# A change to a kernel

A Trainium2 kernel in Tile. Each change is traced through the code before it is run; then its result is given, and at the end why.

## The inputs

From the reference program:

~~~python
D_MODEL = 1024
BATCH = 1
SEQ = 512
DEPTH = 1
HG_HEADS = 4
HG_HD = 128
HG_WIDTH = HG_HEADS * HG_HD
HG_CHUNK = 64
NSA_HEADS = 8
NSA_KV_HEADS = 2
NSA_HD = 64
NSA_GROUP = NSA_HEADS // NSA_KV_HEADS
NSA_WIDTH = NSA_HEADS * NSA_HD
NSA_KV_WIDTH = NSA_KV_HEADS * NSA_HD
N_BRANCH = 3
CMP_BLOCK = 32
CMP_STRIDE = 16
CMP_HIDDEN = 256
SLC_BLOCK = 64
SLC_TOPK = 16
SLC_Q_CHUNK = 64
WIN = 512
WIN_Q_BLOCK = 128
MIX_WIDTH = HG_WIDTH + NSA_WIDTH
ROPE_DIM = NSA_HD // 4
ROPE_THETA = 500000.0
D_FF = 2816
CONV_W = 3
EPS = 1e-6
NEG = -1e30
IN_SIZES = [HG_WIDTH] * 4 + [NSA_WIDTH] + [NSA_KV_WIDTH] * 6 + [N_BRANCH * NSA_HEADS]
IN_COLS = sum(IN_SIZES)
kernel_name = "hymba_hgrn2_nsa_convffn_adaln"
_drawn_inputs = setup_inputs
def setup_inputs(seed: int = 0) -> dict:
    key = jax.random.key(seed)
    ks = jax.random.split(key, 24)
    f32 = jnp.float32
    def nrm(k, shape, s):
        return jax.random.normal(k, shape, f32) * s
    return {
        "x": nrm(ks[0], (BATCH, SEQ, D_MODEL), 1.0),
        "c": nrm(ks[1], (BATCH, D_MODEL), 1.0),
        "positions": (jnp.arange(SEQ, dtype=jnp.int32)[None]
                      + jax.random.randint(ks[2], (BATCH, 1), 0, 4096, dtype=jnp.int32)),
        "w_ada": nrm(ks[3], (DEPTH, D_MODEL, 6 * D_MODEL), D_MODEL ** -0.5),
        "b_ada": nrm(ks[4], (DEPTH, 6 * D_MODEL), 0.02),
        "norm1_g": 1.0 + nrm(ks[5], (DEPTH, D_MODEL), 0.02),
        "w_in": nrm(ks[6], (DEPTH, D_MODEL, IN_COLS), D_MODEL ** -0.5),
        "lb_logits": nrm(ks[7], (DEPTH + 1, HG_WIDTH), 1.0),
        "hg_norm_g": 1.0 + nrm(ks[8], (DEPTH, HG_HD), 0.02),
        "q_norm_g": 1.0 + nrm(ks[9], (DEPTH, NSA_HD), 0.02),
        "k_norm_g": 1.0 + nrm(ks[10], (DEPTH, N_BRANCH, NSA_HD), 0.02),
        "pe_cmp": nrm(ks[11], (DEPTH, 2, CMP_BLOCK, NSA_HD), 0.02),
        "w_cmp1": nrm(ks[12], (DEPTH, 2, CMP_BLOCK * NSA_HD, CMP_HIDDEN), (CMP_BLOCK * NSA_HD) ** -0.5),
        "w_cmp2": nrm(ks[13], (DEPTH, 2, CMP_HIDDEN, NSA_HD), CMP_HIDDEN ** -0.5),
        "w_out": nrm(ks[14], (DEPTH, MIX_WIDTH, D_MODEL), MIX_WIDTH ** -0.5),
        "norm2_g": 1.0 + nrm(ks[15], (DEPTH, D_MODEL), 0.02),
        "w_up": nrm(ks[16], (DEPTH, D_MODEL, 2 * D_FF), D_MODEL ** -0.5),
        "conv_w": nrm(ks[17], (DEPTH, CONV_W, 2 * D_FF), CONV_W ** -0.5),
        "conv_b": nrm(ks[18], (DEPTH, 2 * D_FF), 0.02),
        "w_down": nrm(ks[19], (DEPTH, D_FF, D_MODEL), D_FF ** -0.5),
    }
def setup_inputs(seed=0):
    import zlib
    import numpy as np
    out = dict(_drawn_inputs(seed))
    spreads = {}
    factors = {'norm1_g': 6.484,
     'hg_norm_g': 8.0,
     'q_norm_g': 8.0,
     'k_norm_g': 8.0,
     'pe_cmp': 64.0,
     'norm2_g': 17.031,
     'conv_b': 19.956}
    for name, (base, spread) in spreads.items():
        noise = np.random.default_rng([zlib.crc32(name.encode()), seed]).standard_normal(out[name].shape)
        drawn = base * np.exp(spread * noise) if base else spread * noise
        out[name] = __import__('jax').numpy.asarray(drawn.astype(out[name].dtype))
    for name, factor in factors.items():
        out[name] = (out[name] * factor).astype(out[name].dtype)
    return out
~~~

## The kernel

This version passes the check below. Parts that the changes do not touch are left out, as marked.

~~~python
from contextlib import ExitStack
import numpy as np
import concourse.bass as bass
import concourse.tile as tile
from concourse import mybir
from concourse._compat import with_exitstack
F32 = mybir.dt.float32
F32R = mybir.dt.float32r
BF16 = mybir.dt.bfloat16
I32 = mybir.dt.int32
AF = mybir.ActivationFunctionType
ALU = mybir.AluOpType
AX = mybir.AxisListType
PSUM = bass.MemoryType.PSUM
P = 128
T = 512
NT = T // P
D = 1024
KT = D // P
FF = 2816
NFF = FF // P
EPS = 1e-6
NEG = -1e30
HD = 64
NCMP = 31
LEVELS = (1, 2, 4, 8, 16, 32, 64)
C_IDENT = 0
C_LMASK = 128
C_CMASK = C_LMASK + 64 * len(LEVELS)
C_CAUS = C_CMASK + NT * 32
C_BLK = C_CAUS + P
C_INV = C_BLK + 4
C_ANY = C_INV + 8
C_COLS = C_ANY + NT
ROPE_INV = [1.0, 0.1939227432012558, 0.03760603070259094, 0.007292664609849453,
# ... lines 36 to 54 left out
    return c
@with_exitstack
def hybrid_layer_kernel(ctx: ExitStack, tc: tile.TileContext, d: dict, out: bass.AP, dbg=None):
    nc = tc.nc
    ve, sc, gp, pe, sp = nc.vector, nc.scalar, nc.gpsimd, nc.tensor, nc.sync
    cst = ctx.enter_context(tc.tile_pool(name="cst", bufs=1))
    gran = ctx.enter_context(tc.tile_pool(name="gran", bufs=32))
    wp = ctx.enter_context(tc.tile_pool(name="wp", bufs=2))
    tp = ctx.enter_context(tc.tile_pool(name="tp", bufs=2))
    sm = ctx.enter_context(tc.tile_pool(name="sm", bufs=4))
    psum = ctx.enter_context(tc.tile_pool(name="psum", bufs=8, space=PSUM))
    ctx.enter_context(tc.manual_schedule())
    uid = [0]
    def nm(s):
        uid[0] += 1
        return f"{s}_{uid[0]}"
    def G(shape, dt=F32, s="g"):
        return gran.tile([P] + list(shape), dt, tag="g", name=nm(s))
    def PS(s="ps"):
        return psum.tile([P, 512], F32, tag="b", name=nm(s))
    def TMP(shape, dt=F32, tag="tmp"):
        n = 1
        for a in shape[1:]:
            n *= a
        if n > 256:
            return tp.tile(shape, dt, tag="t2", name=nm(tag), bufs=8)
        return tp.tile(shape, dt, tag="t1", name=nm(tag), bufs=4)
    def SM(shape, tag, dt=F32):
        return sm.tile(shape, dt, tag=tag, name=nm(tag))
    def f32(ap):
        return ap.bitcast(F32)
    def split(hi, lo, src, eng=None):
        sc.copy(hi, src)
        (eng or ve).tensor_tensor(lo, src, f32(hi), ALU.subtract)
    def mm3(o, ah, al, bh, bl, start, stop):
        pe.matmul(o, ah, bh, start=start, stop=False, skip_group_check=True)
        pe.matmul(o, ah, bl, start=False, stop=False, skip_group_check=True)
        pe.matmul(o, al, bh, start=False, stop=stop, skip_group_check=True)
    def dump(name, ap):
        if dbg is not None:
            o = nc.dram_tensor("dbg_" + name, ap.shape, F32, kind="ExternalOutput").ap()
            sp.dma_start(o, f32(ap))
            dbg.append(name)
    def emit(*streams):
        st = [[0, max(n, 1), g] for g, n in streams]
        while st:
            e = min(st, key=lambda e: e[0] / e[1])
            e[0] += 1
            try:
                next(e[2])
            except StopIteration:
                st.remove(e)
    def chain(*gens):
        for g in gens:
            yield from g
    x_view = d["x"].rearrange("b (i p) c -> p (b i) c", p=P)
    ada_view = d["w_ada"].rearrange("b (k p) c -> p (b k) c", p=P)
    win_view = d["w_in"].rearrange("b (k p) c -> p (b k) c", p=P)
    wo_view = d["w_out"].rearrange("b (k p) c -> p (b k) c", p=P)
    wu_view = d["w_up"].rearrange("b (k p) c -> p (b k) c", p=P)
    wd_view = d["w_down"].rearrange("b (k p) c -> p (b k) c", p=P)
    w1_view = d["w_cmp1"].rearrange("b v (m p) c -> p (b v) m c", p=P)
    out_view = out.rearrange("b (i p) c -> p (b i) c", p=P)
    def load(name, shape, *pieces):
        return name, shape, pieces
    def cols256(name, view, col, k0=0, nk=KT):
        return load(name, [nk, 256], (slice(None), view[:, k0:k0 + nk, col:col + 256]))
    loads = [load("q0", [4, 512], (slice(None), win_view[:, 0:4, 2048:2560])),
             load("q4", [4, 512], (slice(None), win_view[:, 4:8, 2048:2560])),
             cols256("ks", win_view, 2816), cols256("kw", win_view, 3072)]
    loads.append(cols256("hq0", win_view, 0))
    for k0 in (0, 4):
        loads.append(load(f"a{k0}", [4, 280], ((slice(None), slice(None), slice(0, 256)),
                                               win_view[:, k0:k0 + 4, 2560:2816]),
                          ((slice(None), slice(None), slice(256, 280)), win_view[:, k0:k0 + 4, 3328:3352])))
    loads += [cols256("hf1", win_view, 768), cols256("hq1", win_view, 256)]
    loads += [load(f"w1{m}", [2, 4, 256], *[((slice(None), b), w1_view[:, b, 4 * m:4 * m + 4, :])
                                            for b in range(2)]) for m in range(4)]
    loads += [cols256(f"hv{p}", win_view, 1024 + 256 * p) for p in range(2)]
    loads += [cols256(f"hg{p}", win_view, 1536 + 256 * p) for p in range(2)]
    loads += [cols256(f"on{q}", wo_view, 256 * q, 4, 4) for q in range(4)]
    loads += [load(f"oh{r}", [2, D], (slice(None), wo_view[:, 2 * r:2 * r + 2])) for r in range(2)]
    for f in range(NFF):
        loads.append(load(f"up{f}", [2, KT, P], *[((slice(None), s), wu_view[:, :, s * FF + f * P:s * FF + (f + 1) * P])
                                                  for s in range(2)]))
    for half in range(2):
        for k0 in range(0, NFF, 4):
            nk = min(4, NFF - k0)
            loads.append(load(f"dn{half}_{k0}", [nk, 512],
                              (slice(None), wd_view[:, k0:k0 + nk, half * 512:half * 512 + 512])))
    issued = []
    def issue():
        if len(issued) < len(loads):
            name, shape, pieces = loads[len(issued)]
            raw = wp.tile([P] + shape, F32, tag="raw", name=nm("raw"))
            for sl, src in pieces:
                sp.dma_start(raw[sl], src)
            issued.append(raw)
    taken = [0]
    def take(name):
        i = taken[0]
        assert loads[i][0] == name, (loads[i][0], name)
        while len(issued) < min(i + 2, len(loads)):
            issue()
        taken[0] += 1
        return issued[i]
    def parts(raw, eng=None):
        hi = wp.tile(list(raw.shape), F32R, tag="whi", name=nm("whi"))
        lo = wp.tile(list(raw.shape), F32R, tag="wlo", name=nm("wlo"))
        split(hi, lo, raw, eng)
        return hi, lo
    ahead = []
    def piece():
        name, _, _ = loads[taken[0] - 1] if ahead_raw else loads[taken[0]]
        if not ahead_raw:
            raw = take(name)
            if name.startswith(("hq", "hf")):
                ahead_raw.extend(raw[:, :, j * P:(j + 1) * P] for j in range(2))
            elif name.startswith("up"):
                ahead_raw.extend(raw[:, s] for s in range(2))
            elif raw.shape[1] == 4 and raw.shape[2] == 256:
                ahead_raw.append(raw)
            else:
                n = raw.shape[1] // 2 if raw.shape[2] == 256 else 2
                ahead_raw.extend(raw[:, a:a + n] for a in range(0, raw.shape[1], n))
        second = name.startswith("up") and len(ahead_raw) == 1
        ahead.append(parts(ahead_raw.pop(0), gp if second else None))
    ahead_raw = []
    def next_parts(more=True):
        if not ahead:
            piece()
        w = ahead.pop(0)
        if more:
            piece()
        return w
    crow = cst.tile([8, P], F32, name="crow")
    sp.dma_start(crow, d["c"].rearrange("b (k p) -> (b k) p", p=P))
    cb = cst.tile([P, C_COLS], F32, name="cb")
    sc.dma_start(cb, d["consts"])
    ident = cb[:, C_IDENT:C_IDENT + P]
    vrow = cst.tile([72, P], F32, name="vrow")
    sc.dma_start(vrow[0:48], d["b_ada"].rearrange("b (k p) -> (b k) p", p=P))
    sc.dma_start(vrow[48:56], d["norm1_g"].rearrange("b (k p) -> (b k) p", p=P))
    sc.dma_start(vrow[56:64], d["norm2_g"].rearrange("b (k p) -> (b k) p", p=P))
    sc.dma_start(vrow[64:72], d["lb_logits"].rearrange("b (k p) -> (b k) p", p=P))
    ada = []
    def load_ada():
        k = len(ada)
        r = []
        for s in range(2):
            t = G([KT, P], s="ada")
            sp.dma_start(t, ada_view[:, :, s * D + k * P:s * D + (k + 1) * P])
            r.append(t)
        ada.append(r)
    load_ada()
    xs = []
    for i in range(NT):
        xi = G([D], s="x")
        sp.dma_start(xi, x_view[:, i, :])
        xs.append(xi)
    raw_f = []
    def load_f():
        r = len(raw_f)
        t = G([4, 256], s="rawf")
        sp.dma_start(t, win_view[:, 4 * r:4 * r + 4, 512:768])
        raw_f.append(t)
    issue()
    load_f()
# ... lines 223 to 226 left out
    posi = cst.tile([P, NT], I32, name="posi")
    sp.dma_start(posi, d["positions"].rearrange("b (i p) -> p (b i)", p=P))
    gains = cst.tile([P, 4, HD], F32, name="gains")
    sp.dma_start(gains[:, 0], d["q_norm_g"][0].partition_broadcast(P))
    sp.dma_start(gains[:, 1:4], d["k_norm_g"][0].partition_broadcast(P))
    ones = cst.tile([P, P], F32, name="ones")
    ve.memset(ones, 1.0)
    mhalf = cst.tile([P, 16], F32, name="mhalf")
# ... lines 235 to 237 left out
    csig = cst.tile([P, 8], F32, name="csig")
    sc.activation(csig, vps[:, 0:8], AF.Tanh, scale=0.5)
    cs = cst.tile([P, 8], F32, name="cs")
# ... lines 241 to 243 left out
    vt = cst.tile([P, 72], F32, name="vt")
    ve.tensor_copy(vt, vps[:, 8:80])
    bsc1 = cst.tile([P, 8], F32, name="bsc1")
    ve.tensor_scalar(bsc1, vt[:, 8:16], 1.0, None, ALU.add)
    ss1 = cst.tile([P, NT], F32, name="ss1")
    rs1 = cst.tile([P, NT], F32, name="rs1")
    def rstd(o, s, scale, eps):
        n = s.shape[-1]
        ve.tensor_scalar(o, s, scale, eps, ALU.mult, ALU.add)
        gp.tensor_tensor(o, o, mhalf[:, 0:n], ALU.pow)
    xnT = [G([2, T], s="xnT") for _ in range(4)]
    def xn_flip(i):
        for half in range(2):
            ps = PS()
            for k in range(4):
                kk = half * 4 + k
                pe.transpose(ps[:, k * P:(k + 1) * P], xs[i][:, kk * P:(kk + 1) * P], ident)
            for e in range(2):
                src = ps[:, e * 256:e * 256 + 256].rearrange("p (k t) -> p k t", k=2)
                ve.tensor_copy(xnT[2 * half + e][:, :, i * P:(i + 1) * P], src)
    a1 = cst.tile([P, 8], F32, name="a1")
    sh1 = cst.tile([P, 8], F32, name="sh1")
    hT = []
    def ada_dve(k):
        raw = ada[k][1]
        for j in range(6):
            c = cs[:, j:j + 1]
            if j < 2:
                ve.tensor_scalar(raw[:, j], raw[:, j], c, None, ALU.mult)
            else:
                ve.scalar_tensor_tensor(raw[:, j % 2], raw[:, j], c, raw[:, j % 2], ALU.mult, ALU.add)
        raw = ada[k][0]
# ... lines 276 to 279 left out
    def ada_pe(k, adc):
        raw = ada[k][0]
        if k == 0:
            for j in range(KT):
                pe.matmul(adc[:, 0:1], raw[:, j], cs[:, j:j + 1], start=(j == 0), stop=(j == KT - 1))
        else:
            for j in range(2):
                pe.matmul(adc[:, 0:1], raw[:, j], ones[:, 0:1], start=(j == 0), stop=(j == 1))
        raw = ada[k][1]
        for j in (6, 7):
            pe.matmul(adc[:, 1:2], raw[:, j], cs[:, j:j + 1], start=(j == 6), stop=False)
        for j in range(2):
            pe.matmul(adc[:, 1:2], raw[:, j], ones[:, 0:1], start=False, stop=(j == 1))
    def h_tile(k, adc):
        ve.tensor_tensor(sh1[:, k:k + 1], adc[:, 0:1], vt[:, k:k + 1], ALU.add)
        ve.scalar_tensor_tensor(a1[:, k:k + 1], adc[:, 1:2], bsc1[:, k:k + 1], vt[:, 48 + k:49 + k],
                                ALU.add, ALU.mult)
        h = G([2, T], F32R, s="hT")
        xk = xnT[k // 2][:, k % 2]
        sc.activation(xk, xk, AF.Identity, bias=sh1[:, k:k + 1], scale=a1[:, k:k + 1])
        split(h[:, 0], h[:, 1], xk)
        hT.append(h)
    def first_weights(k):
        if k % 4 == 0:
            rq[0] = take(f"q{k}") if k else issued[0]
            if k == 0:
                taken[0] = 1
        w = G([2, 512], F32R, s="wq")
        split(w[:, 0], w[:, 1], rq[0][:, k % 4])
        if k % 2 == 0:
            wf[0] = G([2, 2, 256], F32R, s="wf")
            split(wf[0][:, 0], wf[0][:, 1], raw_f[k // 4][:, k % 4:k % 4 + 2])
        return w, wf[0]
# ... lines 313 to 353 left out
    identr = cst.tile([P, P], F32R, name="identr")
    identb = cst.tile([P, P], BF16, name="identb")
    causb = cst.tile([P, P], BF16, name="causb")
# ... lines 357 to 359 left out
    bsc2 = cst.tile([P, 8], F32, name="bsc2")
    ve.tensor_scalar(bsc2, vt[:, 32:40], 1.0, None, ALU.add)
    lbv = cst.tile([P, 4], F32, name="lbv")
    ve.tensor_tensor(lbv, vt[:, 64:68], vt[:, 68:72], ALU.subtract)
    sc.activation(lbv, lbv, AF.Tanh, scale=0.5)
    fc1 = cst.tile([P, 4], F32, name="fc1")
    ve.tensor_scalar(fc1, lbv, 0.25, 0.75, ALU.mult, ALU.add)
    fc2 = cst.tile([P, 4], F32, name="fc2")
    ve.tensor_scalar(fc2, lbv, -0.25, 0.25, ALU.mult, ALU.add)
    fc2n = cst.tile([P, 4], F32, name="fc2n")
    ve.tensor_scalar(fc2n, fc2, -1.0, None, ALU.mult)
    def proj_tok(res, more=True):
        a = [PS("pt") for _ in range(2)]
        for r in range(2):
            hi, lo = next_parts(more or r == 0)
            for i in range(NT):
                sl = slice(i * P, (i + 1) * P)
                o = a[i // 2][:, i % 2 * 256:i % 2 * 256 + 256]
                for kk in range(4):
                    k = 4 * r + kk
                    mm3(o, hT[k][:, 0, sl], hT[k][:, 1, sl], hi[:, kk], lo[:, kk],
                        k == 0 and i % 2 == 0, k == KT - 1)
                if r == 1 and i % 2:
                    res(i // 2, a[i // 2])
                yield
    def proj_T(res, more=True):
        for j in range(2):
            a = PS("pT")
            hi, lo = next_parts(more or j == 0)
            for k in range(KT):
                mm3(a, hi[:, k], lo[:, k], hT[k][:, 0], hT[k][:, 1], k == 0, k == KT - 1)
                if k % 2 == 1:
                    if k == KT - 1:
                        res(j, a)
                    yield
    sn = cst.tile([P, NT, 8], F32, name="sn")
    co = cst.tile([P, NT, 8], F32, name="co")
    ctab = G([NT, 4, HD], s="ctab")
    stab = cst.tile([P, NT, 4, 16], F32, name="stab")
    hgg = cst.tile([P, P], F32, name="hgg")
    sp.dma_start(hgg, d["hg_norm_g"][0].partition_broadcast(P))
    def rope_tables():
# ... lines 402 to 404 left out
        posf = cst.tile([P, NT], F32, name="posf")
        ve.tensor_copy(posf, posi)
        ang = cst.tile([P, NT, 8], F32, name="ang")
        ve.tensor_tensor(ang, posf.unsqueeze(2).to_broadcast([P, NT, 8]),
                         cb[:, C_INV:C_INV + 8].unsqueeze(1).to_broadcast([P, NT, 8]), ALU.mult)
        rnd = cst.tile([P, NT, 8], F32, name="rnd")
        MAGIC = 12582912.0
# ... lines 412 to 414 left out
        for bits in (11, 11, 11):
            e = np.floor(np.log2(abs(rest)))
            q = 2.0 ** (e - bits + 1)
            v = np.floor(rest / q) * q
            pieces.append(float(v))
            rest -= v
        pieces.append(float(np.float32(rest)))
        for m in (2048.0, 1.0):
            ve.tensor_scalar(rnd, ang, float(np.float32(1.0 / (two_pi * m))), MAGIC, ALU.mult, ALU.add)
# ... lines 424 to 442 left out
    def prep(u):
# ... lines 444 to 453 left out
        if n1 is not None:
# ... lines 455 to 465 left out
            for a in range(t1):
# ... lines 467 to 469 left out
                ve.tensor_tensor(dst[:, a, :, :, 0:16], dst[:, a, :, :, 0:16],
                                 rt[:, a].unsqueeze(2).to_broadcast([P, g1, dup, 16]), ALU.add)
            n1.append(dst)
        cur = None
        if u is not None:
# ... lines 475 to 479 left out
        pend[:] = [cur, n1, n2]
    def preps(*units):
        for u in units:
            prep(u)
            yield
    HG = [[None] * 3 for _ in range(2)]
    def hg_forget(pr, j, a):
        h = 2 * pr + j
        if j == 0:
            HG[pr][0] = G([2, T], s="hgT")
            HG[pr][1] = G([2, T], s="hgK")
        th = TMP([P, T])
        sc.activation(th, a, AF.Tanh, scale=0.5)
        ve.tensor_scalar(HG[pr][0][:, j], th, fc2[:, h:h + 1], fc1[:, h:h + 1], ALU.mult, ALU.add)
        ve.tensor_scalar(HG[pr][1][:, j], th, fc2n[:, h:h + 1], fc2[:, h:h + 1], ALU.mult, ALU.add)
    def hg_query(pr, j, a):
        if j == 0:
            HG[pr][2] = G([2, T], s="hgQ")
        th = TMP([P, T])
        sc.activation(th, a, AF.Tanh, scale=0.5)
        ve.scalar_tensor_tensor(HG[pr][2][:, j], th, 1.0, a, ALU.add, ALU.mult)
    for j in range(2):
        hg_forget(0, j, accf[j])
    QS = []
    def q_unit(i):
        def split_q(n):
            qr = n[2][:, 0, :, 0]
            qhl = G([8, 2, HD], F32R, s="qhl")
            split(qhl[:, :, 0, :], qhl[:, :, 1, :], qr)
            n.append(qhl)
        def flip_q(n):
            qs = G([8, P], F32R, s="qs")
            for half in range(2):
                ps = PS()
                for h in range(4):
                    pe.matmul(ps[:, h * P:(h + 1) * P], n[3][:, half * 4 + h].rearrange("p a e -> p (a e)"),
                              identr, start=True, stop=True)
                sc.copy(qs[:, half * 4:half * 4 + 4], ps.rearrange("p (h t) -> p h t", h=4))
            QS.append(qs)
        return accq[i].rearrange("p (a h e) -> p a h e", a=1, e=HD), i, 0, 1, split_q, flip_q
    KK = {}
    VV = G([NT, 2, 2, HD], s="VV")
    kva = {}
    def kv_unit(b, hb):
        a = kva[b, hb].rearrange("p (i kv g e) -> p i kv g e", i=2, kv=2, g=2)
        def copy_v(n):
            sc.copy(VV[:, 2 * hb:2 * hb + 2, b], a[:, :, 1])
            if not KK:
                for g in range(2):
                    for e in range(2):
                        KK[g, e] = G([NT, 2, P], F32R, s="KK")
        def flip_k(n):
            kd = n[2]
            ps = PS()
            for g in range(2):
                for t in range(2):
                    pe.transpose(ps[:, (2 * g + t) * P:(2 * g + t + 1) * P],
                                 kd[:, t, g].rearrange("p a e -> p (a e)"), ident)
            sl = slice(2 * hb, 2 * hb + 2)
            for g in range(2):
                split(KK[g, 0][:, sl, b], KK[g, 1][:, sl, b],
                      ps[:, g * 256:g * 256 + 256].rearrange("p (t n) -> p t n", t=2))
        return a[:, :, 0], 2 * hb, 2 + b, 2, copy_v, flip_k
    gates = cst.tile([P, NT, 24], F32, name="gates")
    kv2 = G([2, 2, 256], s="kv2")
    acca = []
    def proj_a():
        acca.extend(PS("acca") for _ in range(NT))
        for a in range(0, KT, 2):
            hi, lo = next_parts()
            for b in range(2):
                k = a + b
                for i in range(NT):
                    sl = slice(i * P, (i + 1) * P)
                    mm3(acca[i][:, 0:280], hT[k][:, 0, sl], hT[k][:, 1, sl], hi[:, b], lo[:, b],
                        k == 0, k == KT - 1)
                yield
    def a_unit(i):
        def copy_vg(n):
            th = SM([P, 24], "gth")
            sc.activation(th, acca[i][:, 256:280], AF.Tanh, scale=0.5)
            ve.tensor_scalar(gates[:, i], th, 0.5, 0.5, ALU.mult, ALU.add)
            vd = TMP([P, 2, 2, HD], tag="vd")
            sc.copy(vd, acca[i][:, P:2 * P].rearrange("p (g e) -> p g e", e=HD).unsqueeze(2)
                    .to_broadcast([P, 2, 2, HD]))
            n.append(vd)
        def flip_kv(n):
            ps = PS()
            for b in range(2):
                for g in range(2):
                    q = b * 2 + g
                    src = n[3][:, g] if b else n[2][:, 0, g]
                    pe.transpose(ps[:, q * P:(q + 1) * P], src.rearrange("p a e -> p (a e)"), ident)
            pv = ps.rearrange("p (q u two) -> p q u two", q=4, two=2)
            kv = kv2.rearrange("p b g u -> p (b g) u")
            ve.tensor_copy(kv[0:64, :, i * 64:(i + 1) * 64], pv[0:64, :, :, 0])
            sc.copy(kv[64:128, :, i * 64:(i + 1) * 64], pv[64:128, :, :, 1])
        return acca[i][:, 0:P].rearrange("p (a g e) -> p a g e", a=1, e=HD), i, 1, 2, copy_vg, flip_kv
    def put(dct, key):
        def f(hb, a):
            dct[key, hb] = a
        return f
# ... lines 582 to 586 left out
    for r in range(2):
        sp.dma_start(w2[:, :, r], w2_view[:, 0])
    sp.dma_start(w2[:, :, 2], w2_view[:, 1])
    pet = cst.tile([P, 32], F32, name="pet")
    KC = cst.tile([P, 2, 2, 32], F32R, name="KC")
    BD = cst.tile([P, 2, 4, HD], F32, name="BD")
    FL = []
    cps = []
    def cmp_flat():
        ps = PS()
        pe.transpose(ps[:, 0:32], perow, ident[0:32, 0:32])
        ve.tensor_copy(pet, ps[:, 0:32])
        for b in range(2):
            f = G([16, 2, 32], s="flat")
            gp.memset(f[:, :, :, 31:32], 0.0)
            for g in range(2):
                for m2 in range(2):
                    src = kv2[:, b, g, 8 * m2:8 * m2 + 248].rearrange("p (n m) -> p m n", m=8)
                    (gp if g else ve).tensor_tensor(f[:, 8 * m2:8 * m2 + 8, g, 0:31], src,
                                                    pet[:, b * 16 + 8 * m2:b * 16 + 8 * m2 + 8].unsqueeze(2)
                                                    .to_broadcast([P, 8, 31]), ALU.add)
            FL.append(f)
        cps.append(PS("cps"))
    def cmp_hidden(mq):
        w1 = take(f"w1{mq}")
        for m in range(4):
            for b in range(2):
                mm = 4 * mq + m
                pe.matmul(cps[0][64 * b:64 * b + 64, 0:256], FL[b][:, mm].rearrange("p g n -> p (g n)"),
                          w1[:, b, m], start=(mm == 0), stop=(mm == 15))
            yield
    def cmp_out():
        cth = TMP([P, 256], tag="cth")
        sc.activation(cth, cps[0][:, 0:256], AF.Tanh, scale=0.5)
        chs = TMP([P, 256], tag="chs")
        ve.scalar_tensor_tensor(chs, cth, 1.0, cps[0][:, 0:256], ALU.add, ALU.mult)
        yield
        ps = PS()
        for k in range(2):
            pe.transpose(ps[:, k * P:(k + 1) * P], chs[:, k * P:(k + 1) * P], ident)
        chT = TMP([P, 2, 64], tag="chT")
        chV = TMP([P, 2, 2, 4, 32], tag="chV")
        pv = ps[:, 0:256].rearrange("p (k b g n) -> p k b g n", k=2, b=2, g=2)
        ve.tensor_scalar(chT.rearrange("p k (g n) -> p k g n", g=2), pv[:, :, 0], 0.5, None, ALU.mult)
        for k in range(2):
            for g in range(2):
                ve.tensor_scalar(chV[:, k, g], pv[:, k, 1, g].unsqueeze(1).to_broadcast([P, 4, 32]), 0.5,
                                 None, ALU.mult)
        yield
        ps = PS()
        for k in range(2):
            pe.matmul(ps[:, 0:64], w2[:, k, 0:2].rearrange("p a e -> p (a e)"), chT[:, k], start=(k == 0),
                      stop=(k == 1))
        for g in range(2):
            o = ps[:, 64 + g * HD:64 + (g + 1) * HD]
            for k in range(2):
                pe.matmul(o, chV[:, k, g].rearrange("p r n -> p (r n)"), w2[:, k, 2],
                          start=(k == 0), stop=(k == 1))
        split(KC[:, :, 0], KC[:, :, 1], ps[:, 0:64].rearrange("p (g n) -> p g n", g=2))
        for g in range(2):
            ve.tensor_tensor(BD[:, g], ps[:, 64 + g * HD:64 + (g + 1) * HD].unsqueeze(1).to_broadcast([P, 4, HD]),
                             cb[:, C_BLK:C_BLK + 4].unsqueeze(2).to_broadcast([P, 4, HD]), ALU.mult)
        yield
    mixN = [None] * NT
    oTs = {}
    def attn_units():
        us = []
        for i in range(NT):
            for h in range(8):
                us += [(i, h, (0, 1))] if i < 2 else [(i, h, (0,)), (i, h, (1,))]
            us.append((i, None, None))
        return us
    def cmp_scores(i):
        ps = PS("S")
        for h in range(8):
            g = h // 4
            pe.matmul(ps[:, h * 64:h * 64 + 64], QS[i][:, h], KC[:, g], start=True, stop=True)
        pv = ps.rearrange("p (h e n) -> p h e n", h=8, e=2)
        s3 = TMP([P, 8, 32], tag="sc3")
        ve.tensor_tensor(s3, pv[:, :, 0],
                         cb[:, C_CMASK + 32 * i:C_CMASK + 32 * i + 32].unsqueeze(1)
                         .to_broadcast([P, 8, 32]), ALU.add)
        ve.tensor_tensor(s3, pv[:, :, 1], s3, ALU.add)
        mx = SM([P, 8], "cmx")
        ve.tensor_reduce(mx, s3, AX.X, ALU.max)
        ve.tensor_tensor(s3, s3, mx.unsqueeze(2).to_broadcast([P, 8, 32]), ALU.subtract)
        sc.activation(s3, s3, AF.Exp)
        return s3
    def cmp_norm(i, s3):
        su = SM([P, 8], "csu")
        ve.tensor_reduce(su, s3, AX.X, ALU.add)
        ve.reciprocal(su, su)
        gv = gates[:, i].rearrange("p (h b) -> p h b", b=3)
        ve.scalar_tensor_tensor(su, su, cb[:, C_ANY + i:C_ANY + i + 1], gv[:, :, 0], ALU.mult, ALU.mult)
        ve.tensor_tensor(s3, s3, su.unsqueeze(2).to_broadcast([P, 8, 32]), ALU.mult)
    def scores(u):
        i, h, bs = u
        if h is None:
            return cmp_scores(i)
        g, W, n = h // 4, (i + 1) * P, len(bs)
        ps = PS("S")
        o = ps[:, 0:n * W].rearrange("p (b j t) -> p j b t", b=n, t=P)
        bsl = slice(bs[0], bs[0] + n)
        pe.matmul(o, QS[i][:, h], KK[g, 0][:, 0:i + 1, bsl], start=True, stop=False)
        pe.matmul(o, QS[i][:, h], KK[g, 1][:, 0:i + 1, bsl], start=False, stop=False)
        pe.matmul(o[:, i], identb, causb.unsqueeze(1).to_broadcast([P, n, P]), start=False, stop=True)
        mx = SM([P, 2], "mx")
        ve.tensor_reduce(mx[:, 0:n], ps[:, 0:n * W].rearrange("p (b w) -> p b w", b=n), AX.X, ALU.max,
                         negate=True)
        pt = TMP([P, 512], tag="pt")
        su = SM([P, 2], "su")
        for e in range(n):
            sl = slice(e * W, (e + 1) * W)
            sc.activation(pt[:, sl], ps[:, sl], AF.Exp, bias=mx[:, e:e + 1], accum_out=su[:, e:e + 1])
        return pt, su
    def weigh(u, st):
        i, h, bs = u
        if h is None:
            cmp_norm(i, st)
            return st
        pt, su = st
        W, n = (i + 1) * P, len(bs)
        gv = gates[:, i].rearrange("p (h b) -> p h b", b=3)
        ve.reciprocal(su[:, 0:n], su[:, 0:n])
        ve.tensor_tensor(su[:, 0:n], su[:, 0:n], gv[:, h, 1 + bs[0]:1 + bs[0] + n], ALU.mult)
        for e, b in enumerate(bs):
            sl = slice(e * W, (e + 1) * W)
            if b:
                sc.activation(pt[:, sl], pt[:, sl], AF.Copy, scale=su[:, e:e + 1])
            else:
                ve.tensor_scalar(pt[:, sl], pt[:, sl], su[:, e:e + 1], None, ALU.mult)
        return pt
    def flip(u, pt):
        i, h, bs = u
        ps = PS("F")
        n = 2 if h is None else len(bs) * (i + 1)
        src = pt.rearrange("p h n -> p (h n)") if h is None else pt
        for j in range(n):
            pe.transpose(ps[:, j * P:(j + 1) * P], src[:, j * P:(j + 1) * P], ident)
        pT = TMP([P, n * P], tag="pT")
        sc.copy(pT, ps[:, 0:n * P])
        return pT
    def values(u, pT):
        i, h, bs = u
        if h is None:
            for pr in range(4):
                g = pr // 2
                pe.matmul(oTs[i][:, pr],
                          BD[:, g, 2 * (pr % 2):2 * (pr % 2) + 2].rearrange("p a e -> p (a e)"),
                          pT[:, g * P:(g + 1) * P], start=False, stop=(pr == 3), skip_group_check=True)
            m = G([2, 4, P], F32R, s="mixN")
            split(m[:, 0], m[:, 1], oTs[i])
# ... lines 739 to 743 left out
        for e, b in enumerate(bs):
            for j in range(i + 1):
                q = e * (i + 1) + j
                pe.matmul(oTs[i][r:r + 64, h // 2], VV[:, j, b, g], pT[:, q * P:(q + 1) * P],
                          start=(h < 2 and b == 0 and j == 0), stop=False, skip_group_check=True)
    def attention():
        us = attn_units()
        n = len(us)
        st = {}
        for s in range(n + 3):
            if s < n:
                st[s] = scores(us[s])
            if 0 <= s - 1 < n:
                st[s - 1] = weigh(us[s - 1], st[s - 1])
            yield
            if 0 <= s - 2 < n:
                st[s - 2] = flip(us[s - 2], st[s - 2])
            yield
            if 0 <= s - 3:
                values(us[s - 3], st.pop(s - 3))
    A1 = [None]
    def hg_levels(pr, res):
        TT, KS, QP = HG[pr]
        AD = G([2, NT, P], s="hgA")
        for j in range(2):
# ... lines 769 to 773 left out
            ve.tensor_tensor(AD[:, j], ps.rearrange("p (i t) -> p i t", i=NT),
                             ident.unsqueeze(1).to_broadcast([P, NT, P]), ALU.mult)
        (gp if pr else ve).tensor_tensor(QP, QP, TT, ALU.mult)
        tot = TT
        yield
        L = 1
        while L < T:
# ... lines 781 to 798 left out
            elif L == P:
# ... lines 800 to 808 left out
                sc.copy(A1[0][:, pr], ps.rearrange("p (j a t) -> p j a t", j=2, a=2))
            else:
                A2 = G([2, 2, 2, P], s="hgA2")
                for j in range(2):
# ... lines 813 to 819 left out
            if 2 * L < T:
# ... lines 821 to 826 left out
                ve.tensor_tensor(kv[:, :, :, 0, :], kv[:, :, :, 0, :],
                                 tv[:, :, :, 1].unsqueeze(3).to_broadcast([P, 2, nb, L]), ALU.mult)
                nt = TMP([P, 2, 256] if nb > 128 else [P, 2, 128], tag="hgtot")
                ve.tensor_tensor(nt[:, :, 0:nb], tv[:, :, :, 0], tv[:, :, :, 1], ALU.mult)
                tot = nt
# ... lines 832 to 834 left out
    HV = [None] * 2
    HGT = [None] * 2
    def hg_value_out(pr):
        def f(hb, a):
            if hb == 0:
                HV[pr] = G([NT, 256], s="hv")
            sc.copy(HV[pr][:, 2 * hb:2 * hb + 2], a.rearrange("p (i c) -> p i c", i=2))
        return f
    def hg_gate_out(pr):
        def f(hb, a):
            if hb == 0:
                HGT[pr] = G([NT, 256], s="hgt")
            th = TMP([P, T])
            sc.activation(th, a, AF.Tanh, scale=0.5)
            ve.scalar_tensor_tensor(th, th, 1.0, a, ALU.add, ALU.mult)
            gp.tensor_tensor(HGT[pr][:, 2 * hb:2 * hb + 2].rearrange("p i (h e) -> p (i h) e", h=2),
                             th.rearrange("p (h e) -> p h e", h=4),
                             hgg.unsqueeze(1).to_broadcast([P, 4, P]), ALU.mult)
        return f
# ... lines 854 to 857 left out
    def hg_mix(i):
        ps = PS("hgo")
        for h in range(4):
# ... lines 861 to 863 left out
            if i % 2:
                blocks.append((i - 1, A1_[:, j, i // 2]))
            if i >= 2:
                blocks += [(0, A2[:, j, 0, i - 2]), (1, A2[:, j, 1, i - 2])]
# ... lines 868 to 871 left out
        sc.activation(sq, ps, AF.Square)
        s = SM([P, 8], "hss")
        ve.tensor_reduce(s[:, 0:4], sq.rearrange("p (h e) -> p h e", h=4), AX.X, ALU.add)
        r = SM([P, 8], "hrs")
        rstd(r[:, 0:4], s[:, 0:4], 1.0 / P, 4.0 * EPS)
        on = TMP([P, 4, P], tag="on")
        ve.tensor_tensor(on, ps.rearrange("p (h e) -> p h e", h=4),
                         r[:, 0:4].unsqueeze(2).to_broadcast([P, 4, P]), ALU.mult)
        for pr in range(2):
            ve.tensor_tensor(on[:, 2 * pr:2 * pr + 2], on[:, 2 * pr:2 * pr + 2],
                             HGT[pr][:, i].rearrange("p (h e) -> p h e", h=2), ALU.mult)
        ons[i] = on
    def hg_flip(i):
        on = ons.pop(i)
        ps = PS()
        for h in range(4):
            pe.transpose(ps[:, h * P:(h + 1) * P], on[:, h], ident)
        m = G([2, 4, P], F32R, s="mixH")
        split(m[:, 0], m[:, 1], ps.rearrange("p (h t) -> p h t", h=4))
        mixH[i] = m
    ada_last = []
    def ada_half(s, q, row):
        acc = wp.tile([P, 512], F32, tag="adacc", name=nm("adacc"), bufs=2)
        c0 = s * D + q * 512
        if row:
            gp.memset(acc, 0.0)
            sp.dma_start(acc[0:1], d["b_ada"][:, c0:c0 + 512])
        for r in range(4):
            raw = wp.tile([P, 2, 512], F32, tag="araw", name=nm("araw"), bufs=1)
            sp.dma_start(raw, ada_view[:, 2 * r:2 * r + 2, c0:c0 + 512])
            for e in range(2):
                c = cs[:, 2 * r + e:2 * r + e + 1].to_broadcast([P, 512])
                first = not row and r + e == 0
                gp.tensor_tensor(acc if first else raw[:, e], raw[:, e], c, ALU.mult)
                if not first:
                    gp.tensor_tensor(acc, acc, raw[:, e], ALU.add)
                if r == 2 and e == 1 and ada_last:
                    ada_last.pop(0)()
                yield
        return acc
    def ada_rows(s, res):
        for q in range(2):
            acc = yield from ada_half(s, q, True)
            def last(acc=acc, q=q):
                ps = PS()
                pe.matmul(ps, ones, acc, start=True, stop=True)
                sc.copy(res[:, q * 512:(q + 1) * 512], ps)
            ada_last.append(last)
    def ada_cols(s, dst, bias, gain=None):
        for q in range(2):
            acc = yield from ada_half(s, q, False)
            def last(acc=acc, q=q):
                ps = PS()
                for k in range(4):
                    pe.matmul(ps[:, k:k + 1], acc[:, k * P:(k + 1) * P], ones[:, 0:1], start=True, stop=True)
                sl = slice(4 * q, 4 * q + 4)
                ve.tensor_tensor(dst[:, sl], ps[:, 0:4], bias[:, sl], ALU.add)
                if gain is not None:
                    ve.tensor_tensor(dst[:, sl], dst[:, sl], gain[:, sl], ALU.mult)
            ada_last.append(last)
    a2 = cst.tile([P, 8], F32, name="a2")
    sh2 = cst.tile([P, 8], F32, name="sh2")
    gt1 = G([D], s="gt1")
    adas = chain(ada_cols(3, sh2, vt[:, 24:32]), ada_cols(4, a2, bsc2, vt[:, 56:64]), ada_rows(2, gt1))
    def part(g, n):
        for _ in range(n):
            if next(g, g) is g:
                return
            yield
    emit((proj_tok(put(kva, 0)), 8), (preps(*[q_unit(i) for i in range(NT)]), 4))
    emit((proj_tok(put(kva, 1)), 8), (preps(kv_unit(0, 0), kv_unit(0, 1), None), 4), (part(adas, 4), 4))
    emit((proj_T(lambda j, a: hg_query(0, j, a)), 8), (preps(kv_unit(1, 0), kv_unit(1, 1), None), 4), (part(adas, 4), 4))
    emit((proj_a(), 8), (preps(None, None), 3), (part(adas, 4), 4))
    emit((proj_T(lambda j, a: hg_forget(1, j, a)), 8), (preps(*[a_unit(i) for i in range(NT)]), 4), (part(adas, 3), 3))
    emit((proj_T(lambda j, a: hg_query(1, j, a), more=False), 8), (preps(None, None, None), 4), (part(adas, 3), 3))
    cmp_flat()
    attn = attention()
    lev0 = hg_levels(0, As[0])
    lev1 = hg_levels(1, As[1])
    dense = chain(proj_tok(hg_value_out(0)), proj_tok(hg_value_out(1)), proj_tok(hg_gate_out(0)),
                  proj_tok(hg_gate_out(1)))
    emit((part(attn, 14), 14), (chain(*[cmp_hidden(m) for m in range(4)], cmp_out()), 20), (part(lev0, 8), 8),
         (part(adas, 2), 2))
    emit((attn, 96), (dense, 33), (lev0, 33), (lev1, 41), (adas, 32))
    while ada_last:
        ada_last.pop(0)()
    x1 = []
    accn = {}
    def out_nsa(q):
        hi, lo = next_parts(q < 3)
        cols = slice(256 * q, 256 * q + 256)
        xin = wp.tile([P, NT, 256], F32, tag="xin", name=nm("xin"), bufs=1)
        sp.dma_start(xin, x_view[:, :, cols])
        for b in range(2):
            a = PS("on")
            for t in range(2):
                m = mixN[2 * b + t]
                for k in range(4):
                    mm3(a[:, t * 256:t * 256 + 256], m[:, 0, k], m[:, 1, k], hi[:, k], lo[:, k],
                        k == 0, k == 3)
            tt = TMP([P, 2, 256])
            ve.tensor_tensor(tt, a.rearrange("p (i c) -> p i c", i=2),
                             gt1[:, cols].unsqueeze(1).to_broadcast([P, 2, 256]), ALU.mult)
            for t in range(2):
                if q == 0:
                    x1.append(G([D], s="x1"))
                gp.tensor_tensor(x1[2 * b + t][:, cols], xin[:, 2 * b + t], tt[:, t], ALU.add)
    wo = []
    def out_weights(r):
        raw = take(f"oh{r}")
        for e in range(2):
            hi = G([2, 512], F32R, s="woh")
            lo = G([2, 512], F32R, s="wol")
            split(hi, lo, raw[:, e].rearrange("p (c n) -> p c n", n=512))
            wo.append((hi, lo))
    h2T = []
    ss2 = cst.tile([P, NT], F32, name="ss2")
    rs2 = cst.tile([P, NT], F32, name="rs2")
    hxs = {}
    def out_hg(i):
        m = mixH[i]
        dump(f"mixN{i}", mixN[i])
        dump(f"mixH{i}", m)
        for half in range(2):
            cols = slice(half * 512, half * 512 + 512)
            a = PS("oh")
            for k in range(4):
                mm3(a, m[:, 0, k], m[:, 1, k], wo[k][0][:, half], wo[k][1][:, half], k == 0, k == 3)
            tt = TMP([P, T])
            ve.tensor_tensor(tt, a, gt1[:, cols], ALU.mult)
            ve.tensor_tensor(x1[i][:, cols], x1[i][:, cols], tt, ALU.add)
        sq = TMP([P, D], BF16, tag="sq")
        sc.activation(sq, x1[i], AF.Square, accum_out=ss2[:, i:i + 1])
        rstd(rs2[:, i:i + 1], ss2[:, i:i + 1], 1.0 / D, EPS)
        hx = G([D], s="hx")
        ve.tensor_scalar(hx, x1[i], rs2[:, i:i + 1], None, ALU.mult)
        hxs[i] = hx
        dump(f"x1{i}", x1[i])
    def h2_flip(i):
        hx = hxs.pop(i)
        if not h2T:
            h2T.extend((G([2, T], F32R, s="h2h"), G([2, T], F32R, s="h2l")) for _ in range(KT // 2))
        sl = slice(i * P, (i + 1) * P)
        for half in range(2):
            ps = PS()
            for k in range(4):
                kk = half * 4 + k
                pe.transpose(ps[:, k * P:(k + 1) * P], hx[:, kk * P:(kk + 1) * P], ident)
            t = TMP([P, 4, P], tag="h2t")
            for k in range(4):
                kk = half * 4 + k
                sc.activation(t[:, k], ps[:, k * P:(k + 1) * P], AF.Identity, bias=sh2[:, kk:kk + 1],
                              scale=a2[:, kk:kk + 1])
            for e in range(2):
                hi, lo = h2T[2 * half + e]
                split(hi[:, :, sl], lo[:, :, sl], t[:, 2 * e:2 * e + 2])
    cv = cst.tile([P, 176], F32, name="cv")
    def conv_weights():
        cw = d["conv_w"].rearrange("b j (k p) -> (b j k) p", p=P)
        cbv = d["conv_b"].rearrange("b (k p) -> (b k) p", p=P)
        for r in range(2):
            crw = TMP([88, P], tag="crow")
            if r == 0:
                sp.dma_start(crw, cw[0:88])
            else:
                sp.dma_start(crw[0:44], cw[88:132])
                sp.dma_start(crw[44:88], cbv)
# ... lines 1039 to 1055 left out
    gT = []
    us = {}
    ys = {}
    wts = {}
    def up_mm(st, sl, n=1):
        if st not in us:
            us[st] = PS("u")
            if st > 1:
                wts[st] = next_parts()
        hi, lo = wts[st]
        for k in range(KT):
            mm3(us[st][:, sl], hi[:, k], lo[:, k], h2T[k // 2][0][:, k % 2, sl], h2T[k // 2][1][:, k % 2, sl], k == 0,
                k == KT - 1)
    def up_post(st):
        f, s = divmod(st, 2)
        u = us.pop(st)
        c = s * NFF + f
        y = TMP([P, T], tag="y")
# ... lines 1074 to 1079 left out
        else:
            gp.tensor_tensor(ys[0], ys[0], y, ALU.mult)
            if f < NFF - 1:
                g = G([2, T], F32R, s="gT") if f < NFF - 2 else wp.tile([P, 2, T], F32R, tag="araw", name="g20", bufs=1)
                g = (g[:, 0], g[:, 1])
            else:
                g = (TMP([P, T], F32R, tag="ghi"), TMP([P, T], F32R, tag="glo"))
            split(g[0], g[1], ys[0])
            gT.append(g)
    gt2 = wp.tile([P, D], F32, tag="xin", name="gt2", bufs=1)
    ada2 = ada_rows(5, gt2)
# ... lines 1091 to 1093 left out
    conv_weights()
    wts[0] = next_parts(False)
    out_hg(1)
    h2_flip(0)
    wts[1] = next_parts(False)
    out_hg(2)
    h2_flip(1)
# ... lines 1101 to 1117 left out
    for half in range(2):
        for k0 in range(0, NFF, 4):
            for a in range(0, min(4, NFF - k0), 2):
                steps.append((half, k0, a))
    up_post(nst - 2)
    up_post(nst - 1)
    accs = None
    for n, (half, k0, a) in enumerate(steps):
# ... lines 1126 to 1128 left out
        last = k0 + a + 2 == NFF
        order = [(i, b) for i in range(NT) for b in range(2)] if last else [(i, b) for b in range(2) for i in range(NT)]
        for i, b in order:
            k = k0 + a + b
# ... lines 1133 to 1140 left out
_INS = ["x", "c", "positions", "w_ada", "b_ada", "norm1_g", "w_in", "lb_logits", "hg_norm_g", "q_norm_g",
        "k_norm_g", "pe_cmp", "w_cmp1", "w_cmp2", "w_out", "norm2_g", "w_up", "conv_w", "conv_b", "w_down"]
def kernel(**inputs):
    import concourse.bacc as bacc
    from concourse.bass_utils import run_bass_kernel_spmd
    nc = bacc.Bacc("TRN2", target_bir_lowering=False, num_devices=1)
    arrays, d = {}, {}
    for name in _INS + ["consts"]:
        a = shape_constants() if name == "consts" else np.ascontiguousarray(inputs[name])
        arrays[f"in_{name}"] = a
        d[name] = nc.dram_tensor(f"in_{name}", a.shape, mybir.dt.from_np(a.dtype), kind="ExternalInput").ap()
    out = nc.dram_tensor("out_x", (1, T, D), F32, kind="ExternalOutput").ap()
# ... lines 1153 to 1157 left out
~~~

## The check

Each version is built for the chip and then run in the instruction-level simulator with its race detector on. The run must end, and the outputs must be finite and agree with the reference within bounds. A version can fail by a data race, a semaphore race, a deadlock, NaN or inf, wrong values, a read of memory that it has not written, or a refusal by the build. The simulator fills memory that was never written with NaN and refuses most reads of bytes that still belong to an earlier tile. Tile gives a tile its slot at its first write; tiles of one tag take their slots in the order in which the code first writes them, while other ready work may be reordered; a deadlock over slots is found when the kernel is built.

## Change 1, to the kernel above

~~~diff
--- before.py
+++ after.py
@@ -122,14 +122,14 @@
     loads = [load("q0", [4, 512], (slice(None), win_view[:, 0:4, 2048:2560])),
              load("q4", [4, 512], (slice(None), win_view[:, 4:8, 2048:2560])),
              cols256("ks", win_view, 2816), cols256("kw", win_view, 3072)]
-    loads.append(cols256("hq0", win_view, 0))
     for k0 in (0, 4):
         loads.append(load(f"a{k0}", [4, 280], ((slice(None), slice(None), slice(0, 256)),
                                                win_view[:, k0:k0 + 4, 2560:2816]),
                           ((slice(None), slice(None), slice(256, 280)), win_view[:, k0:k0 + 4, 3328:3352])))
-    loads += [cols256("hf1", win_view, 768), cols256("hq1", win_view, 256)]
+    loads += [cols256("hq0", win_view, 0), cols256("hf1", win_view, 768)]
     loads += [load(f"w1{m}", [2, 4, 256], *[((slice(None), b), w1_view[:, b, 4 * m:4 * m + 4, :])
                                             for b in range(2)]) for m in range(4)]
+    loads += [cols256("hq1", win_view, 256)]
     loads += [cols256(f"hv{p}", win_view, 1024 + 256 * p) for p in range(2)]
     loads += [cols256(f"hg{p}", win_view, 1536 + 256 * p) for p in range(2)]
     loads += [cols256(f"on{q}", wo_view, 256 * q, 4, 4) for q in range(4)]
@@ -939,20 +939,19 @@
                 return
             yield
     emit((proj_tok(put(kva, 0)), 8), (preps(*[q_unit(i) for i in range(NT)]), 4))
-    emit((proj_tok(put(kva, 1)), 8), (preps(kv_unit(0, 0), kv_unit(0, 1), None), 4), (part(adas, 4), 4))
-    emit((proj_T(lambda j, a: hg_query(0, j, a)), 8), (preps(kv_unit(1, 0), kv_unit(1, 1), None), 4), (part(adas, 4), 4))
-    emit((proj_a(), 8), (preps(None, None), 3), (part(adas, 4), 4))
-    emit((proj_T(lambda j, a: hg_forget(1, j, a)), 8), (preps(*[a_unit(i) for i in range(NT)]), 4), (part(adas, 3), 3))
-    emit((proj_T(lambda j, a: hg_query(1, j, a), more=False), 8), (preps(None, None, None), 4), (part(adas, 3), 3))
-    cmp_flat()
+    emit((proj_tok(put(kva, 1)), 8), (preps(kv_unit(0, 0), kv_unit(0, 1), None), 3), (part(adas, 4), 4))
+    emit((proj_a(), 8), (preps(kv_unit(1, 0), kv_unit(1, 1), None, None), 4), (part(adas, 4), 4))
     attn = attention()
     lev0 = hg_levels(0, As[0])
     lev1 = hg_levels(1, As[1])
     dense = chain(proj_tok(hg_value_out(0)), proj_tok(hg_value_out(1)), proj_tok(hg_gate_out(0)),
                   proj_tok(hg_gate_out(1)))
-    emit((part(attn, 14), 14), (chain(*[cmp_hidden(m) for m in range(4)], cmp_out()), 20), (part(lev0, 8), 8),
-         (part(adas, 2), 2))
-    emit((attn, 96), (dense, 33), (lev0, 33), (lev1, 41), (adas, 32))
+    emit((proj_T(lambda j, a: hg_query(0, j, a)), 8), (preps(*[a_unit(i) for i in range(NT)]), 4), (part(adas, 4), 4))
+    emit((proj_T(lambda j, a: hg_forget(1, j, a), more=False), 8), (preps(None, None, None), 6), (part(attn, 10), 10), (part(adas, 3), 3))
+    cmp_flat()
+    emit((chain(*[cmp_hidden(m) for m in range(4)], cmp_out()), 20), (part(attn, 16), 16), (part(lev0, 8), 8), (part(adas, 3), 3))
+    emit((proj_T(lambda j, a: hg_query(1, j, a)), 8), (part(attn, 12), 12), (part(lev0, 8), 8), (part(adas, 3), 3))
+    emit((attn, 72), (dense, 33), (lev0, 25), (lev1, 41), (adas, 32))
     while ada_last:
         ada_last.pop(0)()
     x1 = []
~~~

### Trace

1. Hunks in order.
 - `loads` order: `hq0` moves behind `a0`, `a4`; `hq1` moves behind `w10`..`w13`. Touches tag `raw` (2 slots), `whi`, `wlo` and the names asserted by `take`.
 - The `kva, 1` emit: prep weight 4 becomes 3.
 - `proj_a` now runs with the `kv_unit(1, *)` preps, before `hq0`. Touches four `acca` PSUM banks of tag `b` (8 slots).
 - `attn`, `lev0`, `lev1` and `dense` are created earlier; they are generators.
 - `hq0` runs with the `a_unit` preps; `hf1` runs with the last `None` preps, `more=False`, and `part(attn, 10)`.
 - `cmp_flat()` follows. The compression emit now has `part(attn, 16)`, `part(lev0, 8)`.
 - `hq1` gets its own emit with `part(attn, 12)` and `part(lev0, 8)`; the final emit is reweighted.

2. Does the order of `take` calls match `loads`? The list is `q0 q4 ks kw a0 a4 hq0 hf1 w10..w13 hq1 hv0 ...`. Each `next_parts()` prepares one piece ahead. `ks` gives two pieces of 4, `kw` two; the second call on `kw` prepares `a0`'s first piece. `a0` has shape [4, 280], so it takes the `else` branch with n = 2: two pieces; `a4` two more. The four calls of `proj_a` end by preparing `hq0`'s first half. `proj_T` for `hq0` ends by preparing `hf1`'s first half. For `hf1`, `more or j == 0` prepares the second half, and j = 1 with `more=False` prepares nothing. `ahead` and `ahead_raw` are empty, so `take("w10")` meets its name. After `w13`, the next `next_parts()` takes `hq1`, then `hv0`. The assert `loads[i][0] == name` holds throughout.

3. Can tag `raw` deadlock? `take` of index i issues i+1, which needs the slot of i-1. At `w10` the slot asked for is `hf1`'s, whose two splits are already written in code. At `w13` it is `w12`'s, whose matmuls come before the last yield of its generator. At `hq1` it is `w13`'s, finished when the compression emit ends. No later reader holds a slot.

4. PSUM banks with `proj_a` beside `kv_unit(1, *)`. Suppose no accumulator is needed beyond the second prep call after its own (the body of `prep` is partly left out). Entering that emit, the two `kva[1, *]` banks are live; `kva[0, *]` has had two further calls. `acca` adds four, a flip adds one whose readers follow in the same step, and an `ada_last` bank one at most. That is 2 + 4 + 1 + 1 = 8 at the worst. In the `hq0` emit the count is four `acca`, one `pT`, one transient. It fits in `bufs=8`.

5. Do the pipelined preps finish in time? `pend[:] = [cur, n1, n2]` means a unit entered at call t is flipped at t+3. Numbering the calls: q units 1 to 4, kv(0,*) 5 and 6, None 7, kv(1,*) 8 and 9, None 10 and 11, a units 12 to 15, None 16 to 18. The last q flip is call 7, the last K flip call 12, the last `flip_kv` call 18. So `QS` and `KK` are complete before `part(attn, 10)`, and `kv2` is complete before `cmp_flat()`. `gates[:, 0]` comes from unit 12, before attention starts. These reads have their writers.

6. `hg_levels` reads `HG[pr]` only at its first `next`. `lev0` first runs in the compression emit, after `hg_forget(0, ..)` and the `hq0` query have filled `HG[0]`. `lev1` first runs in the last emit, after `hf1` and `hq1`. The body is partly left out, but `TT, KS, QP = HG[pr]` gets three tiles.

7. How far does attention advance, and what does it need? In `attn_units`, i = 0 gives eight head units, indices 0 to 7, and index 8 is `(0, None, None)`. In `attention`, each s has two yields, so the `next` numbered 2s+1 issues `scores(us[s])`. Index 8 therefore arrives at `next` number 17 and calls `cmp_scores(0)`, whose matmul is `pe.matmul(ps[:, h * 64:h * 64 + 64], QS[i][:, h], KC[:, g], ...)`.
 Before the change `part(attn, 14)` stopped at 14, with s = 6, so `KC` was untouched until the compression emit had finished.
 Now `part(attn, 10)` gives nexts 1 to 10 (s = 0 to 4) in the `hf1` emit, and `part(attn, 16)` gives 11 to 26 in the compression emit. Number 17 is the seventh of these.

8. Is `KC` written by then? Its only printed writer is `split(KC[:, :, 0], KC[:, :, 1], ps[:, 0:64]...)` in the third step of `cmp_out`. The chain makes 4 × 4 = 16 steps in `cmp_hidden`, then `cmp_out` steps 17, 18 and 19; the split is in step 19. `emit` picks the smallest done/weight. The seventh attention step is picked at 6/16 = 0.375; the nineteenth compression step at 18/20 = 0.9. Around 0.375 the chain has issued about 8 steps. So `cmp_scores(0)` is written roughly eleven compression steps before the split.
 Could an earlier write cover `KC`? It is created by `cst.tile([P, 2, 2, 32], F32R, name="KC")` after the left-out lines 582 to 586, and no printed line between there and `cmp_scores` writes it; neither `cmp_flat` nor `cmp_hidden` names it.
 Could the schedule swap them? Dependencies come from access history in code order: a read traced first is ordered before a later write, a write-after-read. The read cannot be made to follow the split.

9. Does the trouble stop there? `cmp_scores` adds the mask, takes a maximum and an Exp on those scores; then index 8 reaches `values` at s = 11, `next` 23, the thirteenth in this emit, picked at 12/16 = 0.75. There `BD[:, g, ...]` is read, and `BD` is written in the same step 19 at 0.9. A second tile is read before its first write. The stored `mixN[0]` would carry the bad values into the output.

10. Remaining places. The `t1` tag: `s3` is [P, 8, 32], 256 elements, and its flip comes at `next` 22 before `cth` is due at 16/20 = 0.8, so four slots are not exceeded by these. `adas` has 48 yields in all; the parts total 21 and the final emit runs the rest to the end. `gran`: moving `hq1` later delays one tile and `mixN[0]` arrives sooner, a small change.

11. Weighing. Load order, banks and prep flushes close. The `KC` read closes nowhere: by code order it precedes the tile's only write on every schedule, and `BD` repeats it. The matmul would be reading bytes that were never written, or that belong to no written tile. NaN downstream would be the consequence, and a refusal by the builder is a lesser alternative, but the first event forecast is the read of unwritten memory.

Verdict before the run: it reads memory that it has not written, or goes out of bounds (chance of passing: 3 in 100).

### Result

The version read memory that it had not written, or went out of bounds.

~~~text
RuntimeError: Attempt to read data for sbuf tensor KC_681 (id: 99) accessed memory that's uninitialized
~~~

## Trying a fix

Steps 7 and 8 found this. `KC_681` (id 99) is `KC`, read by `cmp_scores(0)` at attention's 17th `next`, before the split in `cmp_out`; `part(attn, 16)` set it off. At most 16 nexts may precede that split, which also protects `BD` of step 9.

~~~diff
--- before.py
+++ after.py
@@ -950,6 +950,6 @@
     emit((proj_T(lambda j, a: hg_forget(1, j, a), more=False), 8), (preps(None, None, None), 6), (part(attn, 10), 10), (part(adas, 3), 3))
     cmp_flat()
-    emit((chain(*[cmp_hidden(m) for m in range(4)], cmp_out()), 20), (part(attn, 16), 16), (part(lev0, 8), 8), (part(adas, 3), 3))
-    emit((proj_T(lambda j, a: hg_query(1, j, a)), 8), (part(attn, 12), 12), (part(lev0, 8), 8), (part(adas, 3), 3))
+    emit((chain(*[cmp_hidden(m) for m in range(4)], cmp_out()), 20), (part(attn, 6), 6), (part(lev0, 8), 8), (part(adas, 3), 3))
+    emit((proj_T(lambda j, a: hg_query(1, j, a)), 8), (part(attn, 22), 22), (part(lev0, 8), 8), (part(adas, 3), 3))
     emit((attn, 72), (dense, 33), (lev0, 25), (lev1, 41), (adas, 32))
     while ada_last:
~~~

Attention makes 10 + 6 = 16 nexts, ending in s = 7, before the compression emit closes; the 17th opens in the `hq1` emit, after `KC` and `BD` are written. The total before the last emit stays 38, leaving 72. The new risk is slots: `s3`, the small `pT` tiles and the level totals may crowd the four `t1` slots. That alignment stays near the original's, so a pass is likely. Chance of passing: 85 in 100.

The patched version passed the check.

The run confirms the reordering in the simulator; the patched version was not run on a chip. Both changed lines passed together and neither was tested alone. The patch cures the fault: `KC` and `BD` are written before attention's 17th `next`. It gives up ten attention steps beside the compression emit and moves them beside `hq1`. The forecast's slot alignment leaned on the left-out body of `hg_levels`; the pass shows no deadlock, not that alignment.

## Why change 1 failed

The deciding rule, that a tile needs a write before its first read, comes from the check's text. Code order fixes which comes first here, since a read traced before a write stays before it. Before the change the smaller attention share held these reads back until the compression emit had ended.

Not run on a chip: it would be harmed, because by code order the matmul would use whatever bytes lay there.

The trace in hindsight. The forecast was right. Steps 7 and 8 decided it.

Step 9 is false in "`next` 23, the thirteenth in this emit, picked at 12/16 = 0.75". `values` runs after the second yield, so index 8 is reached at number 25, the fifteenth, at 14/16 = 0.875. That is still below 0.9, so the early `BD` read stands. In the patched version number 25 falls in the `hq1` emit, after `BD` is written.

Step 4 is false in "`kva[0, *]` has had two further calls": `kva[0, 1]` enters at call 6 and only call 7 follows.

Steps 4 and 5 lean on the left-out part of `prep`. The failing run settles the `KC` doubt. The patched version keeps the change's load order and prep calls, and it passed, so neither made the check fail.

To carry over. When a change re-weights interleaved generators or moves them between `emit` calls, number the `next` calls, find which one first reads a tile, and compare it with the step that holds that tile's first write.
